# A change to a kernel

A Trainium2 kernel in raw Bass for eight cores. Each change is traced through the code before it is run; then its result is given, and at the end why.

## The inputs

From the reference program:

~~~python
D_MODEL = 1024
BATCH = 8
SEQ = 2048
DEPTH = 4
DEC_BATCH = 128
DEC_SEQ = 4
PAST_LEN = 16384
PAGE_SIZE = 128
N_MIXERS = 4
D_FF = 2816
FFN_HALF = 0.5
EPS = 1e-6
CONV_A_WIDTH = 31
CONV_B_WIDTH = 3
GMLP_WIDTH = D_MODEL
CHUNK = 128
C_HEADS = 8
C_HEAD_DIM = GMLP_WIDTH // C_HEADS
POOL_WINDOWS = (2, 4, 8, 16)
POOL_GROUPS = len(POOL_WINDOWS)
POOL_GROUP_DIM = D_MODEL // POOL_GROUPS
POOL_PAD = max(POOL_WINDOWS) - 1
kernel_name = "hybrid_conv_gmlp_pool_decoder_step"
def setup_inputs(seed: int = 0) -> dict:
    key = jax.random.key(seed)
    ks = jax.random.split(key, 26)
    def nrm(k, shape, scale):
        return jax.random.normal(k, shape, jnp.float32) * scale
    D = D_MODEL
    return {
        "x_prompt": nrm(ks[0], (BATCH, SEQ, D), 1.0),
        "x_sample": nrm(ks[1], (DEC_BATCH, DEC_SEQ, D), 1.0),
        "state_conv_a": nrm(ks[2], (DEC_BATCH, CONV_A_WIDTH - 1, D), 0.5),
        "state_conv_b": nrm(ks[3], (DEC_BATCH, CONV_B_WIDTH - 1, D), 0.5),
        "state_pool": nrm(ks[4], (DEC_BATCH, POOL_PAD, D), 1.0),
        "norm_g": 1.0 + nrm(ks[5], (DEPTH, 6, D), 0.05),
        "ffn_w_in": nrm(ks[6], (DEPTH, 2, D, 2 * D_FF), D ** -0.5),
        "ffn_w_down": nrm(ks[7], (DEPTH, 2, D_FF, D), D_FF ** -0.5),
        "a_w_in": nrm(ks[8], (D, 2 * D), D ** -0.5),
        "a_conv_w": nrm(ks[9], (CONV_A_WIDTH, D), CONV_A_WIDTH ** -0.5),
        "a_conv_b": nrm(ks[10], (D,), 0.02),
        "a_ln_g": 1.0 + nrm(ks[11], (D,), 0.05),
        "a_ln_b": nrm(ks[12], (D,), 0.02),
        "a_w_out": nrm(ks[13], (D, D), D ** -0.5),
        "b_w_in": nrm(ks[14], (D, 3 * D), D ** -0.5),
        "b_conv_w": nrm(ks[15], (CONV_B_WIDTH, D), CONV_B_WIDTH ** -0.5),
        "b_w_out": nrm(ks[16], (D, D), D ** -0.5),
        "c_w_in": nrm(ks[17], (D, 2 * GMLP_WIDTH), D ** -0.5),
        "c_ln_g": 1.0 + nrm(ks[18], (GMLP_WIDTH,), 0.05),
        "c_ln_b": nrm(ks[19], (GMLP_WIDTH,), 0.02),
        "c_ws": nrm(ks[20], (C_HEADS, CHUNK, CHUNK), CHUNK ** -0.5),
        "c_bs": 1.0 + nrm(ks[21], (C_HEADS, CHUNK), 0.1),
        "c_w_out": nrm(ks[22], (GMLP_WIDTH, D), GMLP_WIDTH ** -0.5),
        "d_w_group": nrm(ks[23], (POOL_GROUPS, POOL_GROUP_DIM, POOL_GROUP_DIM), POOL_GROUP_DIM ** -0.5),
        "d_scale": 1.0 + nrm(ks[24], (D,), 0.1),
    }
~~~

## The kernel

This version passes the check below. Parts that the changes do not touch are left out, as marked.

~~~python
import contextlib
import heapq
import numpy as np
import concourse.bass as bass
import concourse.mybir as mybir
from concourse.bass_utils import run_bass_kernel_spmd
F32 = mybir.dt.float32
BF16 = mybir.dt.bfloat16
AF = mybir.ActivationFunctionType
ALU = mybir.AluOpType
NCORES = 8
D = 1024
# ... lines 13 to 24 left out
CT = 256
# ... lines 26 to 28 left out
STAGES = [('F', 0, 0), ('M', 0, 0), ('F', 0, 1), ('F', 1, 0), ('M', 1, 0), ('F', 1, 1),
          ('F', 2, 0), ('M', 2, 0), ('F', 2, 1), ('F', 3, 0), ('F', 3, 1)]
NSTG = len(STAGES)
# ... lines 32 to 37 left out
class Eng:
# ... lines 39 to 43 left out
    def wait_ge(self, sem, v):
        if self.e is None or self.seen.get(id(sem), 0) >= v:
            return
        self.seen[id(sem)] = v
        self.e.wait_ge(sem, v)
# ... lines 49 to 76 left out
class Sig:
# ... lines 78 to 81 left out
        self.at = {}
    def up(self, key, by=1):
        self.n += by
        self.at[key] = self.n
        return self.sem, by
    def of(self, key, strict=True):
        assert not strict or key in self.at, (self.name, key)
        return self.sem, (self.at[key] if strict else self.at.get(key, 1))
# ... lines 90 to 93 left out
        self.P = 64 if self.split else 128
# ... lines 95 to 98 left out
class Cols:
    def __init__(self, idx, off, npr, ns, toks):
        self.idx, self.off, self.npr, self.ns, self.toks = idx, off, npr, ns, toks
        self.n = npr + ns
        self.sl = slice(off, off + self.n)
def group_tiles(g):
    toks = list(range(8)) + ([8] if g == 0 else [])
    mix = [Cols(0, 0, 384, 0, [0, 1, 2]), Cols(1, 384, 384, 0, [3, 4, 5]), Cols(2, 768, 256, NS if g == 0 else 0, [t for t in toks if t > 5])]
    ffn = mix if g == 0 else [Cols(0, 0, 512, 0, [0, 1, 2, 3]), Cols(1, 512, 512, 0, [4, 5, 6, 7])]
    return toks, mix, ffn
def build_plan():
    plan = []
    srcs = []
    def cast(key, spec):
        plan.append((key, 'cast', len(srcs)))
        srcs.append(spec)
    for i, (kind, l, s) in enumerate(STAGES):
        if kind == 'M' and l == 0:
            for q in range(4):
                cast(('ai', q, 0), ('in', 'a_w_in', q * 256))
                cast(('ai', q, 1), ('in', 'a_w_in', D + q * 256))
            for j in range(2):
                for key in (('W', 2 * j), ('W', 2 * j + 1), ('C', j), ('F', j)):
                    plan.append((key, 'lent', None))
            for j in range(2, 4):
                plan.append((('F', j), 'lent', None))
            for kb in range(4):
                cast(('ao', kb), ('row', 'a_w_out', kb))
        elif kind == 'M' and l == 1:
            for q in range(4):
                for part in (2, 1, 0):
                    cast(('bi', q, part), ('in', 'b_w_in', part * D + q * 256))
# ... lines 131 to 140 stand in the diff
            for q in range(NQ):
                if i == KD and q == 8:
                    for j in range(2):
                        plan.append((('sp32', j), 'raw', ('sp', j)))
                    for j in range(2):
                        plan.append((('sphl', j), 'lent', None))
                cast(('fi', i, q, 0), ('ffi', l, s, q * 256))
                cast(('fi', i, q, 1), ('ffi', l, s, DFF + q * 256))
            if i == KD:
                for j in range(2):
                    plan.append((('dw32', j), 'raw', ('dw', j)))
                plan.append((('ds', 0), 'raw', ('ds', 0)))
                plan.append((('dwb', 0), 'lent', None))
            for kb in range(NQ):
                cast(('fd', i, kb), ('ffd', l, s, kb))
                if i == KD and kb == 5:
                    plan.append((('lo', 0), 'lent', None))
                    plan.append((('hi', 0), 'lent', None))
                    plan.append((('gpm', 0), 'raw', ('g', 3 * 6 + 3)))
                    plan.append((('gpf', 0), 'raw', ('g', 3 * 6 + 4)))
# ... lines 161 to 163 left out
        self.big, self.nbytes, self.top = big, nbytes, 0
    def at(self, off, shape, dt):
        n = int(np.prod(shape))
        nb = n * (4 if dt == F32 else 2)
        assert off % 4 == 0 and nb % 4 == 0 and off + nb <= self.nbytes, ("SBUF", off, nb, self.nbytes)
        v = self.big[:, off // 4:(off + nb) // 4]
        if dt != F32:
            v = v.bitcast(dt)
        names = "abcde"[:len(shape)]
        if len(shape) > 1:
            v = v.rearrange("p (%s) -> p %s" % (" ".join(names), " ".join(names)), **{names[i]: shape[i] for i in range(len(shape) - 1)})
        return v
# ... lines 176 to 184 left out
class Order:
    def __init__(self):
        self.heap = []
        self.n = 0
    def add(self, task, at=None):
        t = next(task, None) if at is None else at
        if t is not None:
            self.n += 1
            heapq.heappush(self.heap, (t, self.n, task))
    def upto(self, t):
        while self.heap and self.heap[0][0] <= t:
            due, n, task = heapq.heappop(self.heap)
            self.add(task)
    def play(self):
        self.upto(1e18)
def build_program():
# ... lines 201 to 204 left out
        return nc.dram_tensor(name, shape, F32, kind="ExternalInput").ap()
    def dout(name, shape):
        return nc.dram_tensor(name, shape, F32, kind="ExternalOutput").ap()
# ... lines 208 to 232 left out
    with contextlib.ExitStack() as st:
# ... lines 234 to 239 left out
        big = st.enter_context(nc.sbuf_tensor("big", [128, SB_BYTES // 4], F32))
# ... lines 241 to 312 left out
        SLOT, PREV, DUE, REL, LDV = {}, {}, {}, {}, {}
        HOLDS = []
        pet, BK, COL, BUF, XNS = {}, {}, {}, {}, {}
        ORD = {}
        strict = [False]
        def at(s, key):
            return sig(s).of(key, strict[0])
        def up(s, key, by=1):
# ... lines 321 to 325 left out
        def slot_at(key, shape, dt=BF16, off=0):
            return A.at(ring0 + SLOT.get(key, 0) * SLOT_BYTES + off, shape, dt)
        def loaded(key):
            return sig(land_sig(key)).of(key, strict[0])
        def land_sig(key):
            return RAW[key[1]] if key[1] in RAW else 'ld%d' % SLOT.get(key, 0)
        def prev(key):
            return [at(*x) for x in PREV.get(key, ())]
# ... lines 334 to 337 left out
        def via(k, t):
            i = k % NSTG
            kind, l, s = STAGES[i]
            if t == 8:
                return 'pe'
            if kind == 'M' and l == 0:
                return 'pe'
            if kind == 'M' and l == 2:
                return 'pe' if t < 3 else 'dma'
            if kind == 'M':
                return 'dma'
            return 'pe' if t >= 7 else 'dma'
        def kseq(k, t):
            return sum(len(groups[x // NSTG][0]) for x in range(k)) + groups[k // NSTG][0].index(t)
        C_SQ, C_RS, C_H, C_SQ2, C_RS2, C_X, C_T, C_XN = 0.2, 1.6, 2.8, 4.1, 5.5, 6.7, 8.2, 8.9
        def silu_time(k, ct, c):
            return pet[('ln', k, ct)] + 0.2 + (2.6 if ct != 's' else 0.9) * (1 + c // 4) + 0.5 * (c % 4)
        XR_ITEMS = {}
# ... lines 356 to 377 stand in the diff
            def bank(key, free_by, n=1):
                if n == 2 and P.ptr % 2:
                    P.ptr = (P.ptr + 1) % 8
                b = P.ptr
                P.ptr = (P.ptr + n) % 8
                for i in range(n):
                    for x in P.own[b + i]:
                        e.wait_ge(*at(*x))
                    P.own[b + i] = free_by
# ... lines 387 to 390 left out
            def xn_wait(k, toks):
                for t in toks:
                    while (k, t) not in XNS:
                        due, n, task = heapq.heappop(P.bg.heap)
                        P.t = max(P.t, due)
                        P.bg.add(task)
                    s, T = XNS[(k, t)]
                    P.t = max(P.t, T)
                    e.wait_ge(*at(s, (k, t)))
            def chan_group(out, wv, c0, nt):
                for kc in range(8):
                    m = e.matmul(out, lhsT=wv[:, kc, c0:c0 + 128], rhs=xn[:, kc, nt.sl], start=(kc == 0), stop=(kc == 7))
                P.t += 8 * cost(nt.n)
# ... lines 404 to 410 stand in the diff
                out = bk(b).bitcast(BF16)
                for c in range(tk.w // 128):
# ... lines 413 to 416 left out
                XNS[(k, t)] = ('ac_xn', P.t + 1.5)
            def chain_out(k, t, T, last=False):
# ... lines 419 to 425 stand in the diff
                else:
                    XNS[(k2, t)] = ('tr%d' % (kseq(k2, t) % 3), Tx + 4.5)
# ... lines 428 to 430 left out
            def ffn_in(k):
# ... lines 432 to 435 left out
                for q, n in in_order(k, nts, lead):
                    nt = nts[n]
                    if i == KD and g == 0 and (q, n) == (NQ - 1, 0):
                        P.bg.add(past_sums(g))
                    for j in (2 * q, 2 * q + 1):
                        P.bg.upto(P.t)
                        xn_wait(k, nt.toks)
                        for part, s in ((0, 'pe_gate'), (1, 'pe_up')):
# ... lines 444 to 449 left out
                            REL[key] = (P.t, [(s, (k, n, j))])
                        ORD[k].append((n, j))
            def tok_tile(k, t, lhs, keys, ready, last):
                tk = TOK[t]
                P.bg.upto(P.t)
# ... lines 455 to 457 left out
                for kb, key in enumerate(keys):
                    ready(kb)
                    e.wait_ge(*loaded(key))
                    wv = slot_at(key, [2, D])
                    for kc in (2 * kb, 2 * kb + 1):
# ... lines 463 to 466 left out
                    if kb == len(keys) - 1:
                        m.then_inc(*up('pe_tok', (k, t)))
                        mark(('tok', k, t))
                    elif last:
                        m.then_inc(*up('pe_wd', key))
                    if last:
                        REL[key] = (P.t, [('pe_tok', (k, t))] if kb == len(keys) - 1 else [('pe_wd', key)])
            def ffn_down(k):
                g, i = divmod(k, NSTG)
                toks, _, nts = groups[g]
                keys = [(g, 'fd', i, kb) for kb in range(NQ)]
                final = k == NK - 1
                if i == KD:
                    for key in (('dw32', 0), ('dw32', 1), ('ds', 0)):
                        REL[(g,) + key] = (P.t + 10.0, [('dv_dwb', k)])
                    if g == 0:
                        for j in range(2):
                            REL[(g, 'sp32', j)] = (P.t - 15.0, [('dv_sphl', j)])
                for t in toks[:-1] if final else toks:
                    n = next(x.idx for x in nts if t in x.toks)
                    def ready(kb):
                        for j in (2 * kb, 2 * kb + 1):
                            e.wait_ge(*at('dv_g', (k, n, j)))
                    tok_tile(k, t, lambda kc, tk: gb[:, kc, tk.sl], keys, ready, t == toks[-1])
                    if i == KD:
                        P.bg.add(pool_mixer(k, t, P.t))
                    else:
# ... lines 494 to 499 stand in the diff
                P.bg.upto(P.t)
                b = bank(('tok', k, t), [], 2)
                for hf in range(2):
                    for kb, key in enumerate(keys):
                        for j in (2 * kb, 2 * kb + 1):
# ... lines 505 to 507 left out
                        for kc in (2 * kb, 2 * kb + 1):
# ... lines 509 to 512 left out
                for key in keys:
                    REL[key] = (P.t, [])
            def mixer_a(k):
                g = k // NSTG
# ... lines 517 to 524 stand in the diff
                            key = (g, 'ai', c // 2, part)
                            b = bank((s, k, nt.idx, c), [('ac_sg', (k, nt.idx, c)) if part else ('dv_glu', (k, nt.idx, c))])
                            e.wait_ge(*loaded(key))
                            m = chan_group(bk(b)[:, 0:nt.n], slot_at(key, [8, 256]), (c % 2) * 128, nt)
                            m.then_inc(*up(s, (k, nt.idx, c)))
                            mark((s, k, nt.idx, c))
                            REL[key] = (P.t, [(s, (k, nt.idx, c))])
                        ORD[k].append((nt.idx, c))
                def conv(i):
                    ct, hf, si = items[i]
                    x = i % NXB[g]
                    n = CT if ct != 's' else NS
                    for c in item_cs(items[i]):
                        P.bg.upto(P.t)
                        b = bank(('cv', k, ct, c), [('ac_cv', (k, ct, c)), ('dv_cv', (k, ct, c))])
                        e.wait_ge(*at('xr%d' % x, (k, i)))
                        if ct != 's':
                            e.wait_ge(*at('dv_xr', (k, i)))
                        e.wait_ge(*at('dv_W', (k, c // 2)))
                        wv = slot_at((g, 'W', c // 2), [64, 32])
                        for r in range(8):
                            for q in range(4):
                                if ct == 's':
                                    rhs = xrs[x][:, q, c % 2, r * 64:r * 64 + 64]
                                else:
                                    rhs = xr[x][:, q, c % 4, 4 * r:4 * r + CT]
                                m = e.matmul(bk(b)[32 * q:32 * q + 32, 0:n], lhsT=wv[:, (c % 2) * 32 + r * 4 + q, :], rhs=rhs, start=(r == 0), stop=(r == 7))
                        P.t += 8 * (n / 2400.0 + 0.0145)
                        m.then_inc(*up('pe_cv', (k, ct, c)))
                        mark(('cv', k, ct, c))
                        mark(('cvi', k, i))
                    for w in range(4):
                        REL[(g, 'W', w)] = (P.t, [('pe_cv', (k, ct, c))])
                    if ct != 's' or si % 2 == 1:
                        P.bg.add(stats(ct, hf), P.t + 2.2)
                def stats(ct, hf):
                    nb = 2 if ct != 's' else 1
                    Pn = 128 if ct != 's' else NS
                    ch = half_no(ct, hf)
                    cbv = slot_at((g, 'C', ch % 2), [4, CT if ct != 's' else NS])
# ... lines 565 to 573 left out
                    m.then_inc(*up('pe_st', (k, ct, hf)))
                    P.t += 0.06 * 8 * nb
                    mark(('st', k, ct, hf))
                    REL[(g, 'C', ch % 2)] = (P.t, [('pe_st', (k, ct, hf))])
# ... lines 578 to 583 left out
                    for i, c0 in enumerate((nb, 4)):
                        for kk in range(nb):
                            m = e.matmul(bk(b)[:, i * 256 + kk * 128:i * 256 + kk * 128 + Pn], lhsT=L[0:Pn, c0 + kk:c0 + kk + 1].broadcast_to([Pn, 128]),
# ... lines 587 to 594 left out
                    if ct >= 2:
                        for h2 in range(2):
                            REL[(g, 'F', 2 * (ct % 2) + h2)] = (T, [('ac_ln', (k, ct, 4 * h2 + 3))])
                keys = [(g, 'ao', kb) for kb in range(4)]
                def outs(ts):
                    for t in ts:
                        ct = 's' if t == 8 else t // 2
                        while (k, ct) not in normed:
                            due, n, task = heapq.heappop(P.bg.heap)
                            P.t = max(P.t, due)
                            P.bg.add(task)
                        P.bg.upto(silu_time(k, ct, 0))
                        def ready(kb):
                            P.t = max(P.t, silu_time(k, ct, 2 * kb + 1) + 0.7)
# ... lines 609 to 631 stand in the diff
                ORD[k] = []
                order = [(q, n) for n in range(3) for q in range(2)] + [(q, n) for q in (2, 3) for n in range(3)]
                for q, n in order:
                    nt = nts[n]
                    for c in (2 * q, 2 * q + 1):
                        P.bg.upto(P.t)
                        xn_wait(k, nt.toks)
                        for part, s, free in ((2, 'pe_bx', 'ac_sg'), (1, 'pe_bc', 'dv_z'), (0, 'pe_bb', 'dv_yb')):
# ... lines 640 to 645 left out
                            REL[key] = (P.t, [(s, (k, n, c))])
                        ORD[k].append((n, c))
                T0 = P.t - 7.0
                keys = [(g, 'bo', kb) for kb in range(4)]
                for t in toks:
                    n = next(x.idx for x in nts if t in x.toks)
                    def ready(kb):
                        e.wait_ge(*at('dv_yb', (k, n, 2 * kb)))
# ... lines 654 to 660 stand in the diff
                ORD[k] = []
                vkeys = [(g, 'cv', kb) for kb in range(4)]
                okeys = [(g, 'co', kb) for kb in range(4)]
                def vpart(nt):
                    for t in nt.toks:
                        tk = TOK[t]
                        P.bg.upto(P.t)
                        xn_wait(k, [t])
                        b = bank(('v', k, t), [('ac_v', (k, t))], 2)
                        for kb, key in enumerate(vkeys):
                            e.wait_ge(*loaded(key))
                            wv = slot_at(key, [2, D])
                            for kc in (2 * kb, 2 * kb + 1):
# ... lines 674 to 676 left out
                            if kb < 3 and t == toks[-1]:
                                m.then_inc(*up('pe_wd', key))
                                REL[key] = (P.t, [('pe_wd', key)])
                        m.then_inc(*up('pe_v', (k, t)))
                        mark(('v', k, t))
                        REL[vkeys[3]] = (P.t, [('pe_v', (k, t))])
                def upart(nt):
                    for c in range(8):
                        key = (g, 'cu', c // 2)
                        P.bg.upto(P.t)
# ... lines 687 to 691 left out
                        REL[key] = (P.t, [('pe_u', (k, nt.idx, c))])
                def spart(nt):
                    for hh in range(8):
                        P.bg.upto(P.t)
                        b = bank(('s', k, nt.idx, hh), [('dv_s', (k, nt.idx, hh))])
                        for t in nt.toks:
                            e.wait_ge(*at('dv_vh', (k, t)))
                            v = vh[BUF.get(('vh', k, t), 0)]
# ... lines 700 to 707 left out
                def outs(ts):
                    for t in ts:
                        n = next(x.idx for x in nts if t in x.toks)
                        def ready(kb):
                            e.wait_ge(*at('dv_us', (k, n, 2 * kb)))
                            e.wait_ge(*at('dv_us', (k, n, 2 * kb + 1)))
                        tok_tile(k, t, lambda kc, tk: xn[:, kc, tk.sl], okeys, ready, t == toks[-1])
                        chain_out(k, t, P.t)
# ... lines 716 to 722 left out
                T0 = P.t
                upart(nts[2])
# ... lines 725 to 731 stand in the diff
                for j in range(2):
                    e.wait_ge(*at('dv_sphl', j))
# ... lines 734 to 742 left out
                for j in range(2):
                    REL[(g, 'sphl', j)] = (P.t, [('pe_sp', 0)])
            def pool_mixer(k, t, T):
# ... lines 746 to 757 left out
                for c in range(8):
                    g4 = c // 2
                    cs = slice(c * 128, (c + 1) * 128)
                    if tk.split:
                        ln, ch = tk.parts[c // 4][0], slice((c % 4) * 128, (c % 4) * 128 + 128)
                        e.matmul(dp[:, c * 128:c * 128 + 64], lhsT=hi[ln, ch], rhs=Bn[ln, g4, :], start=True, stop=False)
                        m = e.matmul(dp[:, c * 128:c * 128 + 64], lhsT=lo[ln, ch], rhs=Bn[ln, g4, :], start=False, stop=True)
                    elif first:
                        x32 = tmp[BUF.get(('x32', k, t), 0)]
# ... lines 767 to 781 left out
                e.wait_ge(*at('dv_dwb', k))
# ... lines 783 to 791 left out
                T2 = P.t + C_T
                if t == groups[g][0][-1]:
                    for nm in ('lo', 'hi', 'dwb'):
                        REL[(g, nm, 0)] = (P.t, [('pe_dm', (k, t))] + ([('dhs', k)] if g + 1 < NG and nm != 'dwb' else []))
                    for nm in ('gpm', 'gpf'):
                        REL[(g, nm, 0)] = (T2, [('dv_x', (k + 1, t))])
# ... lines 798 to 811 left out
            def setup_bs():
# ... lines 813 to 815 left out
                M = tmp[1]
                m = e.matmul(bk(b)[:, 0:64], lhsT=M[0:16, 0:128], rhs=M[0:16, 0:64], start=True, stop=True)
# ... lines 818 to 824 stand in the diff
            P.bg.add(setup_bs())
            for k in range(NK):
                kind, l, s = STAGES[k % NSTG]
                mark(('stage', k))
                if kind == 'F':
                    ffn_in(k)
                    mark(('down', k))
# ... lines 832 to 834 left out
            P.bg.play()
# ... lines 836 to 841 left out
        def h_ready(k2, t):
            if k2 % NSTG == 0:
                return 'x%d' % t, (k2, t)
            return ('dd_h' if (k2 - 1) % NSTG == KD else 'dv_h'), (k2 - 1, t)
        def h_time(k2, t):
            return pet[('x', k2, t)] - (C_T - C_SQ2)
        def xbuf(k2, t):
            return kseq(k2, t) % 3
# ... lines 850 to 853 left out
        def act_program(e):
            O = Order()
            sg_free, gate_free = {}, {}
            rot = {3: 0, 2: 0}
            def sg_take(key, n):
# ... lines 859 to 861 left out
                for (w2, i2), x in gate_free.items():
                    if w2 != w or i2 == i:
                        e.wait_ge(*at(*x))
# ... lines 865 to 871 stand in the diff
                if 'junk' in sg_free:
                    e.wait_ge(*at(*sg_free['junk']))
# ... lines 874 to 879 left out
            def pre(k2, t):
                tk = TOK[t]
                yield h_time(k2, t)
                e.wait_ge(*at(*h_ready(k2, t)))
                square(h[:, t, 0:tk.w], t, ('r2', k2, t), 'ac_sq2', (k2, t))
                if ('xt', k2, t) in pet:
                    yield pet[('xt', k2, t)] + 0.3
                    e.wait_ge(*at('pe_x', (k2, t)))
                    bb = bk(BK[('x', k2, t)]).bitcast(BF16)
# ... lines 889 to 892 left out
                    e.activation(out=o_, in_=i_, func=AF.Copy).then_inc(*up('ac_xn', (k2, t)))
# ... lines 894 to 923 left out
            def a_state(k):
                for c in range(8):
                    yield pet[('pe_av', k, 0, c)] + 8.0
# ... lines 927 to 929 left out
            def a_sample(k):
                for c in range(8):
                    yield pet[('pe_av', k, 2, c)] + 1.6
# ... lines 933 to 935 left out
            def a_tail(k):
                yield pet[('pe_av', k, 2, 7)] + 3.0
                e.wait_ge(*at('dv_glf', 7))
                e.activation(out=gluf[:, :, 0:30], in_=gluf[:, :, 0:30], func=AF.Copy, scale=0.5).then_inc(*up('ac_glf', 0))
            def a_conv(k, it):
                g = k // NSTG
                ct, hf, si = it
                n = CT if ct != 's' else NS
                ch = half_no(ct, hf)
                cbv = slot_at((g, 'C', ch % 2), [4, n])
# ... lines 946 to 957 stand in the diff
                    e.activation(out=cbv[:, c - 4 * hf, 0:n], in_=ps, func=AF.Identity, bias=vT[:, c, V_ACB:V_ACB + 1]).then_inc(*up('ac_cv', (k, ct, c)))
            def a_silu(k, ct):
                g = k // NSTG
                n = CT if ct != 's' else NS
                c0 = 1024 if ct == 's' else ct * CT
                for c in range(8):
# ... lines 964 to 966 left out
                    e.activation(out=xn[:, c, c0:c0 + n], in_=fv[:, c % 4, 0:n], func=AF.Silu,
# ... lines 968 to 1056 left out
            for k in range(NK):
                kind, l, s = STAGES[k % NSTG]
# ... lines 1059 to 1089 left out
        def dve_program(e):
# ... lines 1091 to 1118 left out
            def pre(k2, t):
# ... lines 1120 to 1128 left out
                e.wait_ge(*at('po_r2', (k2, t)))
                if k2 and (k2 - 1) % NSTG == KD:
                    e.wait_ge(*loaded(((k2 - 1) // NSTG, 'gpf', 0)))
                    gp = slot_at(((k2 - 1) // NSTG, 'gpf', 0), [D], F32)
                else:
                    e.wait_ge(*at('gr', k2 - 1) if k2 else at('ac_g0', 0))
# ... lines 1135 to 1158 left out
            def post_last(k, t):
# ... lines 1160 to 1171 left out
                c0, c1 = col(('rl', 0)), col(('rl', 1))
                e.scalar_tensor_tensor(out=c0, in0=c0, scalar=4.0 * EPS, in1=c1, op0=ALU.add, op1=ALU.add).then_inc(*up('dv_rsl', 0))
                yield pet[('lasth', 1)] + 2.5
                e.wait_ge(*at('po_rl', 0))
                for i in range(2):
                    e.wait_ge(*at('dv_tl', i))
                    e.scalar_tensor_tensor(out=tmp[x][:, hs[i]], in0=tmp[x][:, hs[i]], scalar=c0, in1=h[:, t, hs[i]], op0=ALU.mult, op1=ALU.add).then_inc(*up('dv_hl', i))
            def ffn(k):
# ... lines 1180 to 1182 left out
                for x, (n, j) in enumerate(ORD[k]):
                    nt = nts[n]
                    yield pet[('pe_up', k, n, j)] + 0.15
                    if x == 0 and prior[0] == 'M':
                        if prior[1] == 0:
                            e.wait_ge(*at('osap', 0) if g == NG - 1 else at('osan', 0))
                        elif prior[1] == 1 and g == 0:
                            e.wait_ge(*at('osbn', 0))
                        elif prior[1] == 2 and g == 0:
# ... lines 1192 to 1194 left out
                    w, i = BUF.get(('sg', k, n, j), (3, 0))
# ... lines 1196 to 1205 left out
                    e.tensor_copy(out=glub[:, :, 0:30], in_=glu_halo[:, :, :]).then_inc(*up('dv_gpad', ('h', k)))
                e.memset(glub[:, :, 30 + GP:32 + GP], 0.0).then_inc(*up('dv_gpad', k))
# ... lines 1208 to 1214 stand in the diff
                    e.wait_ge(*at('po_set', 'ss3'))
                    e.tensor_tensor(out=slot_at((g, 'W', i), [64, 32]), in0=sstack.unsqueeze(1).broadcast_to([128, 64, 32]),
                                    in1=wex[:, i * 64:(i + 1) * 64].unsqueeze(2).broadcast_to([128, 64, 32]), op=ALU.mult).then_inc(*up('dv_W', (k, i)))
            def a_glu(k):
                g = k // NSTG
                nts = groups[g][1]
                for n, c in ORD[k]:
                    nt = nts[n]
                    yield pet[('pe_av', k, n, c)] + 0.15
                    e.wait_ge(*at('pe_av', (k, n, c)))
                    e.wait_ge(*at('ac_sg', (k, n, c)))
                    w, i = BUF.get(('sg', k, n, c), (3, 0))
                    s = sg3[i]
                    ps = bk(BK[('pe_av', k, n, c)])
# ... lines 1229 to 1235 left out
            def a_halo(k):
                g = k // NSTG
                yield pet[('pe_av', k, 2, 7)] + 1.5
                e.wait_ge(*at('dv_glu', (k, 2, 7)))
                e.tensor_copy(out=glu_halo[:, :, :], in_=glub[:, :, GP:GP + 30]).then_inc(*up('dv_halo', g))
            def a_replica(k, i):
                g = k // NSTG
                ct, hf, si = XR_ITEMS[g][i]
# ... lines 1244 to 1272 left out
                    e.tensor_scalar(out=fv[:, c % 4, 0:n], in0=bk(BK[('cv', k, ct, c)])[:, 0:n], scalar1=vT[:, c, V_ACB:V_ACB + 1], scalar2=None,
                                    op0=ALU.add).then_inc(*up('dv_cv', (k, ct, c)))
            def a_norm(k, ct):
# ... lines 1276 to 1282 left out
                e.wait_ge(*at('pe_st', (k, ct, 0)))
# ... lines 1284 to 1286 left out
                e.wait_ge(*at('pe_st', (k, ct, 1)))
# ... lines 1288 to 1442 left out
            def d_past(k):
                g = k // NSTG
                for j, n in enumerate((128, 112)):
                    yield pet[('down', k)] - 18.5 + 2 * j
                    e.wait_ge(*at('ac_sph', j))
                    hl = slot_at((g, 'sphl', j), [2, D])
                    e.tensor_tensor(out=hl[0:n, 1, :], in0=slot_at((g, 'sp32', j), [D], F32)[0:n, :], in1=hl[0:n, 0, :], op=ALU.subtract).then_inc(*up('dv_sphl', j))
            def d_weights(k):
                g = k // NSTG
                yield pet[('down', k)] + 3.0
                for s in prev((g, 'dwb', 0)):
                    e.wait_ge(*s)
                dwb = slot_at((g, 'dwb', 0), [4, 2, 256])
                e.wait_ge(*loaded((g, 'ds', 0)))
                for i in range(2):
                    e.wait_ge(*loaded((g, 'dw32', i)))
                    wv = slot_at((g, 'dw32', i), [2, 2, 256], F32)
                    for gi in range(2):
                        gg = 2 * i + gi
                        m = e.tensor_tensor(out=dwb[:, gg, :, :], in0=wv[:, gi, :, :],
                                            in1=slot_at((g, 'ds', 0), [D], F32)[:, gg * 256:(gg + 1) * 256].unsqueeze(1).broadcast_to([128, 2, 256]), op=ALU.mult)
                        yield pet[('down', k)] + 3.0 + 1.0 * gg
                m.then_inc(*up('dv_dwb', k))
            def d_tile(k, t):
                g = k // NSTG
                tk = TOK[t]
# ... lines 1469 to 1481 left out
                yield T + C_T + 1.1
# ... lines 1483 to 1568 left out
            for k in range(NK):
                kind, l, s = STAGES[k % NSTG]
# ... lines 1571 to 1602 left out
        def xr_waits(e, k, i):
            g = k // NSTG
            ct, hf, si = XR_ITEMS[g][i]
# ... lines 1606 to 1616 left out
            if i >= NXB[g]:
                p = XR_ITEMS[g][i - NXB[g]]
# ... lines 1619 to 1621 left out
        def xr_piece(k, i, s_, q):
            g = k // NSTG
            ct, hf, si = XR_ITEMS[g][i]
# ... lines 1625 to 1632 left out
        def pool_program(e):
            O = Order()
# ... lines 1635 to 1639 left out
                e.tensor_tensor(out=s, in0=s, in1=nhalf[0:s.shape[0], 0:n], op=ALU.pow).then_inc(*up(name, key))
            def loads():
# ... lines 1642 to 1648 stand in the diff
                        e.wait_ge(*at('x%d' % (0, 0, 3, 3, 6, 6, 6, 7)[i], (0, (0, 0, 3, 3, 6, 6, 6, 7)[i])))
                    if key in HELD:
                        e.wait_ge(*at(*HELD[key]))
# ... lines 1652 to 1717 left out
        outs = {}
        def sp_program(e):
            O = Order()
            outs.clear()
            def store(name, key, out, in_):
                e.dma_start(out=out, in_=in_).then_inc(*up(name, key, 16))
                outs[name] = key
# ... lines 1725 to 1750 left out
            def norm_rows(k):
                g, i = divmod(k, NSTG)
                kind, l, s = STAGES[i]
                r0 = 6 * l
                if kind == 'M':
                    rows = r0 + 3, r0 + 4
                elif s == 0:
                    rows = r0 + 1, r0 + 2
                else:
                    rows = r0 + 5, (r0 + 6 if l < 3 else 0)
# ... lines 1761 to 1767 stand in the diff
                        e.wait_ge(*at('dv_x32', (k - 1, t)))
                    else:
# ... lines 1770 to 1777 left out
            def pre(k2, t):
                if (k2, t) in XNS and XNS[(k2, t)][0][0:2] == 'tr':
                    yield pet[('x', k2, t)]
                    e.wait_ge(*at('dv_x', (k2, t)))
                    e.dma_start(out=xn[:, :, TOK[t].sl], in_=xmb[xbuf(k2, t)][0:128, :], transpose=True).then_inc(*up('tr%d' % xbuf(k2, t), (k2, t), 16))
            def final(k, t):
# ... lines 1784 to 1786 left out
                if k == NK - 1 and t == last_tok(k):
                    x = BUF.get(('dv_tmp', k, t), 0)
# ... lines 1789 to 1793 left out
                i = BUF.get(('dv_tmp', k, t), 0)
# ... lines 1795 to 1800 left out
            def raw(key, kind, arg):
                yield DUE[key]
# ... lines 1803 to 1895 left out
            for k in range(NK):
                kind, l, s = STAGES[k % NSTG]
                g = k // NSTG
                O.add(norm_rows(k))
                if (kind, l) == ('M', 0):
                    for i in range(len(XR_ITEMS[g])):
                        O.add(a_replica(k, i))
                    O.add(a_out(k))
                elif (kind, l) == ('M', 1):
                    O.add(b_out(k))
                elif (kind, l) == ('M', 2) and g == 0:
# ... lines 1907 to 1911 left out
            for name, key in outs.items():
                e.wait_ge(*at(name, key))
        HELD, LAND = {}, {}
        def place_loads():
# ... lines 1916 to 1919 left out
            for key, kind, arg in plan:
                f, s = heapq.heappop(free)
# ... lines 1922 to 1938 stand in the diff
                heapq.heappush(free, (T, s))
            for (x, g), keys in together.items():
# ... lines 1941 to 1970 left out
def _weight_stream(W):
    plan1, srcs = build_plan()
    out = np.empty((len(srcs), 128, SLOT_EL), np.float32)
    def cols(w, c0):
        return w.reshape(8, 128, -1)[:, :, c0:c0 + 256].transpose(1, 0, 2).reshape(128, SLOT_EL)
# ... lines 1976 to 1987 left out
def kernel(x_prompt, x_sample, state_conv_a, state_conv_b, state_pool,
# ... lines 1989 to 2026 left out
    def get(i, name, shape):
        return np.asarray(R[i][name], dtype=np.float32).reshape(shape)
# ... lines 2029 to 2042 left out
~~~

## The check

Each version is built for the chip and then run in the instruction-level simulator with its race detector on. The run must end, and the outputs must be finite and agree with the reference within bounds. A version can fail by a data race, a semaphore race, a deadlock, NaN or inf, wrong values, a read of memory that it has not written, or a refusal by the build. The simulator fills memory that was never written with NaN and refuses most reads of bytes that still belong to an earlier tile. The race detector takes semaphore waits and drains, with what follows from them, as order. Queue order serves between TensorE's matmuls and transposes, except in the row-tile case below; on another engine it does not order a compute instruction's write after an earlier compute instruction's read, whatever the distance. It also counts as data races, when nothing orders them, two engines on one PSUM bank and 32-partition quadrant, reads included; two matmuls from different row tiles of one tiling mode into one bank and quadrant; and two Pool instructions in which different Q7 cores both read or both write the same 16 partitions, the cores being counted from each operand's start partition. A wait on an engine's compute instruction covers its earlier compute instructions. Most reads of SBUF or PSUM bytes last written under another tensor's name are refused, padding included.

## Change 1, to the kernel above

~~~diff
--- before.py
+++ after.py
@@ -131,10 +131,10 @@
             for kb in range(4):
                 cast(('bo', kb), ('row', 'b_w_out', kb))
         elif kind == 'M':
+            for kb in range(4):
+                cast(('cv', kb), ('rowv', 'c_w_in', kb))
             for q in range(4):
                 cast(('cu', q), ('in', 'c_w_in', q * 256))
-            for kb in range(4):
-                cast(('cv', kb), ('rowv', 'c_w_in', kb))
             for kb in range(4):
                 cast(('co', kb), ('row', 'c_w_out', kb))
         else:
@@ -356,22 +356,26 @@
         for g in range(NG):
             it = [(ct, hf, None) for ct in range(GP // CT) for hf in range(2)]
             if g == 0:
-                it += [('s', i // 2, i) for i in range(4)]
+                it = it[0:5] + [('s', 0, 0)] + it[5:6] + [('s', 0, 1), ('s', 1, 2)] + it[6:7] + [('s', 1, 3)] + it[7:8]
             XR_ITEMS[g] = it
         NXB = {0: 2, 1: 3}
         def item_cs(it):
             ct, hf, si = it
             return [2 * si, 2 * si + 1] if ct == 's' else list(range(4 * hf, 4 * hf + 4))
+        def half_before(g, ct, hf):
+            cts = [x[0] for x in XR_ITEMS[g] if x[1] == hf]
+            return cts[cts.index(ct) - 1]
         def half_no(ct, hf):
             return 2 * (GP // CT) + hf if ct == 's' else 2 * ct + hf
         class Pe:
             t = 0.0
+            lastx = 0.0
             ptr = 0
             own = {}
             bg = None
         def pe_program(e):
             P = Pe()
-            P.t, P.ptr, P.own, P.bg = 17.0, 0, {b: [] for b in range(8)}, Order()
+            P.t, P.lastx, P.ptr, P.own, P.bg = 17.0, 0.0, 0, {b: [] for b in range(8)}, Order()
             XNS.clear()
             HOLDS.clear()
             normed = set()
@@ -404,7 +408,7 @@
                 return m
             def transposes(k, t):
                 tk = TOK[t]
-                yield pet.get(('x', k, t), P.t)
+                yield pet[('x', k, t)] + (4.0 if t == 8 else 1.0)
                 b = bank(('x', k, t), [('ac_xn', (k, t))])
                 e.wait_ge(*at('dv_x', (k, t)))
                 x = xmb[kseq(k, t) % 3]
@@ -419,7 +423,8 @@
                 if k % NSTG == NSTG - 1 and (k // NSTG == NG - 1 or t == 8):
                     return
                 k2 = k + 1
-                Tx = T + C_T + (10.0 if k % NSTG == NSTG - 1 else 0.0)
+                Tx = max(T + C_T + (10.0 if k % NSTG == NSTG - 1 else 0.0), P.lastx + 4.2)
+                P.lastx = Tx
                 pet[('x', k2, t)] = Tx
                 if via(k, t) == 'pe':
                     P.bg.add(transposes(k2, t))
@@ -494,6 +499,8 @@
                         chain_out(k, t, P.t)
                 if final:
                     last_tile(k, toks[-1], keys)
+                elif i == NSTG - 1:
+                    HOLDS.append((P.t - 8.0, P.t + 9.0, 'x7', k + 1, 7))
             def last_tile(k, t, keys):
                 tk = TOK[t]
                 n = 1
@@ -517,8 +524,8 @@
                 toks, nts, _ = groups[g]
                 items = XR_ITEMS[g]
                 ORD[k] = []
-                def proj(nt):
-                    for c in range(8):
+                def proj(nt, c0, c1):
+                    for c in range(c0, c1):
                         P.bg.upto(P.t)
                         xn_wait(k, nt.toks)
                         for part, s in ((1, 'pe_ag'), (0, 'pe_av')):
@@ -609,23 +616,36 @@
                             e.wait_ge(*at('ac_ln', (k, ct, 2 * kb + 1)))
                         tok_tile(k, t, lambda kc, tk: xn[:, kc, tk.sl], keys, ready, t == toks[-1])
                         chain_out(k, t, P.t)
-                proj(nts[0])
-                proj(nts[1])
+                proj(nts[0], 0, 8)
+                proj(nts[1], 0, 4)
                 conv(0)
+                proj(nts[1], 4, 8)
                 conv(1)
-                proj(nts[2])
+                proj(nts[2], 0, 2)
                 conv(2)
+                proj(nts[2], 2, 5)
                 conv(3)
-                outs([0, 1])
+                proj(nts[2], 5, 8)
                 conv(4)
+                outs([0])
                 conv(5)
-                outs([2, 3])
-                conv(6)
-                conv(7)
-                outs([4])
-                for i in range(8, len(items)):
-                    conv(i)
-                outs(toks[5:])
+                outs([1])
+                if g == 0:
+                    conv(6)
+                    outs([2])
+                    conv(7)
+                    conv(8)
+                    outs([3])
+                    conv(9)
+                    conv(10)
+                    outs([4])
+                    conv(11)
+                    outs([5, 8, 6, 7])
+                else:
+                    conv(6)
+                    outs([2])
+                    conv(7)
+                    outs([3, 4, 5, 6, 7])
             def mixer_b(k):
                 g = k // NSTG
                 toks, nts, _ = groups[g]
@@ -654,7 +674,7 @@
                         e.wait_ge(*at('dv_yb', (k, n, 2 * kb + 1)))
                     tok_tile(k, t, lambda kc, tk: yb_b[:, kc, tk.sl], keys, ready, t == toks[-1])
                     chain_out(k, t, P.t)
-                HOLDS.append((T0, pet[('x', k + 1, toks[-1])] + 2.0, k + 1, 7))
+                HOLDS.append((T0, pet[('x', k + 1, toks[-1])] + 2.0, XNS[(k + 1, 7)][0], k + 1, 7))
             def mixer_c(k):
                 g = k // NSTG
                 toks, nts, _ = groups[g]
@@ -725,7 +745,7 @@
                 outs([0, 1])
                 spart(nts[2])
                 outs(toks[2:])
-                HOLDS.append((T0, pet[('x', k + 1, toks[-1])] + 2.0, k + 1, 7))
+                HOLDS.append((T0, pet[('x', k + 1, toks[-1])] + 2.0, XNS[(k + 1, 7)][0], k + 1, 7))
             def past_sums(g):
                 yield P.t
                 b = bank('sp', [('ac_ss', 0)])
@@ -818,7 +838,7 @@
                 m.then_inc(*up('pe_set', 'bs'))
             start_tasks()
             for t in groups[0][0]:
-                Tf = (19.0, 20.5, 22.0, 27.0, 29.0, 31.0, 35.0, 37.0, 38.5)[t]
+                Tf = (17.5, 19.2, 20.9, 27.0, 29.0, 31.0, 35.0, 37.0, 38.5)[t]
                 pet[('x', 0, t)] = Tf
                 P.bg.add(transposes(0, t))
             P.bg.add(setup_tc())
@@ -865,7 +885,7 @@
                 BUF[('sg',) + key] = (w, i)
                 return (sg2w if w == 2 else sg3)[i][:, 0:n], (w, i)
             def first():
-                yield 13.0
+                yield 13.5
                 e.wait_ge(*at('pe_g0', 0))
                 e.activation(out=gpre, in_=bk2(BK['g0']), func=AF.Copy).then_inc(*up('ac_g0', 0))
             def junk_free(name, key):
@@ -946,12 +966,11 @@
                 sqv = slot_at((g, 'C', ch % 2), [4, n], BF16, 2048)
                 for c in item_cs(it):
                     yield pet[('cv', k, ct, c)] + 0.15
-                    if ch < 2:
+                    if ct == 0:
                         for s in prev((g, 'C', ch)):
                             e.wait_ge(*s)
                     else:
-                        pc, ph = ((ch - 2) // 2, ch % 2)
-                        e.wait_ge(*at('pe_st', (k, pc, ph)))
+                        e.wait_ge(*at('pe_st', (k, half_before(g, ct, hf), hf)))
                     e.wait_ge(*at('pe_cv', (k, ct, c)))
                     ps = bk(BK[('cv', k, ct, c)])[:, 0:n]
                     e.activation(out=sqv[:, c - 4 * hf, 0:n], in_=ps, func=AF.Square, bias=vT[:, c, V_ACB:V_ACB + 1])
@@ -1208,7 +1227,7 @@
             def a_weights(k):
                 g = k // NSTG
                 for i in range(4):
-                    yield pet[('pe_av', k, 0, 2 * i)] + 1.0
+                    yield pet[('pe_av', k, 0, 4)] + 4.0 * i
                     for s in prev((g, 'W', i)):
                         e.wait_ge(*s)
                     e.wait_ge(*at('cst', 0))
@@ -1642,7 +1661,7 @@
                 for i, (key, kind, arg) in enumerate(plan):
                     if kind != 'cast':
                         continue
-                    yield DUE[key]
+                    yield max(DUE[key], (4.0, 4.0, 20.0, 20.0, 30.0, 30.0, 30.0, 30.0)[i] if i < 8 else 31.0)
                     for s in prev(key):
                         e.wait_ge(*s)
                     if i < 8:
@@ -1761,7 +1780,7 @@
                 need = groups[(k - 1) // NSTG][0] if k else []
                 now = groups[g][0]
                 T = max([pet[('x', k, t)] for t in now] + [pet[('tok', k - 1, t)] for t in need])
-                yield T + 0.3
+                yield T + 12.0
                 for t in need:
                     if (k - 1) % NSTG == KD:
                         e.wait_ge(*at('dv_tmp', (k - 1, t)))
@@ -1922,17 +1941,17 @@
                 SLOT[key] = s
                 PREV[key] = back[s]
                 if kind != 'lent':
-                    t = max(t, f + 0.3)
-                    for a, b, k2, t2 in HOLDS:
+                    t = max(t, f + 0.3, d - 4.0)
+                    for a, b, s2, k2, t2 in HOLDS:
                         if a <= t < b:
                             t = b
-                            HELD[key] = XNS[(k2, t2)][0], (k2, t2)
+                            HELD[key] = s2, (k2, t2)
                     x = land_sig(key)
                     count[x] = count.get(x, 0) + 16
                     sig(x).at[key] = count[x]
                     if kind == 'raw':
                         together.setdefault((x, key[0]), []).append(key)
-                    d = max(t + 1.5, d) + (4.2 if kind == 'cast' else 2.5)
+                    d = max(t + 2.0, d) + (3.2 if kind == 'cast' else 2.5)
                     LAND[key] = d
                 DUE[key] = max(t, f)
                 T, back[s] = REL[key]
~~~

### Trace

1. The diff, in order.
   - Plan for mixer C: the `cv` loads move ahead of `cu`. This touches ring slots and `ld` semaphores.
   - `XR_ITEMS[0]`: the four 's' items now sit among the prompt items, which affects buffers `xr`/`xrs`, `i % 2`.
   - `half_before`: names the previous user of a `C` half.
   - `Pe.lastx` and `transposes`/`chain_out`: planned times only.
   - `ffn_down` adds a HOLD on `x7`. The HOLDS tuples grow to five fields.
   - `proj(nt, c0, c1)`: half projections. The conv/outs schedule of mixer A is rewritten and ends with `outs([5, 8, 6, 7])` for g = 0.
   - Start times `Tf`, `first`, `a_weights`, the first loads and `norm_rows`: times only.
   - `a_conv`: wait on the `C` half through `half_before`.
   - `place_loads`: unpacking and spacing of loads.

2. The plan hunk. `vpart` reads `vkeys`, which are `cv`, and `upart` reads `cu`. Each matmul block still has `e.wait_ge(*loaded(key))`, and slots come from `heapq.heappop(free)` in plan order with `PREV[key] = back[s]`. The order changes which slot is used, not who waits. Closed by those waits.

3. `XR_ITEMS[0]` by hand. Items are 0 (0,0), 1 (0,1), 2 (1,0), 3 (1,1), 4 (2,0), 5 ('s',0,0), 6 (2,1), 7 ('s',0,1), 8 ('s',1,2), 9 (3,0), 10 ('s',1,3), 11 (3,1). The g = 0 schedule calls conv 0 to 11 once each, and the g = 1 schedule calls 0 to 7 once each. Count agrees.
   Does any item read GLU not yet projected? Items 2 and 3 (columns 256 to 511) need channels 0-3 and 4-7 of `nts[0]` and `nts[1]`. All of these come before `conv(1)` ends. Items 4 and later follow `proj(nts[2], 5, 8)`. The samples in item 5 need all of `nts[2]`, which is also done. The PE order holds no cycle here. The replica waits are in left-out lines, `p = XR_ITEMS[g][i - NXB[g]]` being the visible start.

4. `half_before`, hf 0: `cts` = [0, 1, 2, 's', 's', 3]. For 's', index 3 gives 2; for 3, index 5 gives 's'. hf 1 has the same list. Is `pe_st (k, 's', 0)` raised before ct 3 waits on it? `stats('s', 0)` is queued when si = 1 (item 7) at P.t + 2.2. `conv(8)` takes about 0.7 us of planned time, and `outs([3])` carries P.t further, so `P.bg.upto(P.t)` at `conv(9)` emits it ahead of conv 9. ACT's wait before overwriting the half therefore has a producer earlier on PE. For ct 0 the branch is `prev((g, 'C', ch))`, with ch 0 or 1. Ordered.

5. `C` release. `REL[(g, 'C', ch % 2)]` is overwritten by the last stats call, which is ct 3 for both halves (items 9 and 11). Each slot is thus released after its last reader. `W` is released by the last conv, item 11, whose `pe_cv` comes after all earlier convs in PE order. Closed.

6. The `xmb` buffer with tile 8 moved. `kseq(k, t) % 3` uses the position in `toks`: within a stage tile 5 has 5, tile 8 has 8, tile 6 has 6, tile 7 has 7. Tiles 5 and 8 share a buffer, and 8 is still the next user after 5. Tiles 6 and 7 keep their own. No index changes.

7. The order [5, 8, 6, 7] and the weight release. `group_tiles(0)` gives `toks = list(range(8)) + [8]`, so `toks[-1]` is 8. The unchanged call is `tok_tile(k, t, lambda kc, tk: xn[:, kc, tk.sl], keys, ready, t == toks[-1])`. `last` means "last reader of the `ao` slots". Trips:
   - t = 0 to 5: `last` False, no release.
   - t = 8: `last` True. For kb 0 to 2, `m.then_inc(*up('pe_wd', key))` and `REL[key] = (P.t, [('pe_wd', key)])`; for kb 3, `REL[key] = (P.t, [('pe_tok', (k, 8))])`.
   - t = 6, then 7: `last` False. They still read `wv = slot_at(key, [2, D])` for all four `ao` slots and leave `REL` alone.
   Before the change the tail was `toks[5:]` = 5, 6, 7, 8, so tile 8 really was last. Now two whole tiles read the slots after their release.

8. Does anything else hold the next load of those slots? `place_loads` does `T, back[s] = REL[key]` and pushes the slot as free at T. The next taker gets `PREV` = [pe_wd of that key], or for kb 3 [pe_tok of tile 8], and `loads()` waits only on `prev(key)` and, if held, `HELD`. The visible HOLDS come from mixers B and C and the group's last FFN, not mixer A.
   PE waits of tiles 6 and 7 on `loaded(key)` concern the old load, already seen, so they cannot hold the new one off.

9. Could Pool's queue order it by accident, through Pool's `po_r2` work for tiles 6 and 7 placed before the load? Estimate with conv 11 ending at 0. Tile 5 ends near 3.5 and tile 8 near 7, since ct 's' is normalised earlier, so `ao` is free at about 4 to 7. Tiles 6 and 7 first pass `silu_time(k, 3, ...)`: stats at 2.2, then the norm, then about 7 us more, giving tile 6 near 13 to 16.5 and tile 7 ending near 20. The four `W` slots and C1 go first at about 3.2 us each, so the first `ao` slot is taken near 14, before Pool would reach tile 7's `po_r2`. With that estimate the DMA write is issued with only tile 8's count behind it, and the reads of tile 7, likely tile 6 too, are unordered with it. The ring size is left out, so a long backlog could hide it, but the printed lines order nothing.

10. The rest. `outs` for g = 1 ends at 7 = `toks[-1]`: sound. `XNS[(k + 1, 7)][0]` is now taken at append time, after `chain_out` for 7 set it. `x7` with key (k + 1, 7) is the group's input load, which `h_ready` names the same way. `a_weights` moves times only; conv still waits on `dv_W`. Time hunks change issue order but keep their waits.

11. Weighing. The riskiest place is step 7: a weight load, as a DMA, may overwrite an `ao` slot while tiles 6 and 7 still stream it through the array. The only semaphore waited on here counts tile 8. Wrong values could also follow, but the detector would meet the unordered write first. The forecast is a data race on the ring slots in mixer A of the first group.

Verdict before the run: it fails with a data race (chance of passing: 12 in 100).

### Result

The version failed with a data race.

~~~text
RaceCondition: Single-core race (core 0)
WRITE(big) without proper synchronization with prior op READ(big) which is PE instruction #3522, but this WRITE is only synchronized with PE instructions through #3521. The current op is SDMA packets on SWDGE queue 0 (qPoolDynamic) engines 0,1,2,3,4,5,6,7,8,9,10,11,12,13,14,15 (#57 on engine 0).
Prior Instruction I-4000 :  PE Matmult out=[dt.float32@ps2_set:[[1024, 128], [1, 512]]] in=[dt.bfloat16@big_set+57712:[[106416, 128], [1, 512]], dt.bfloat16@big_set+41584:[[106416, 128], [1, 128]]] start_tensor_calc=True stop_tensor_calc=False tile_size=(128, 128) tile_position=(0, 0) 
Current Instruction I-43942 :  PL DMACopy out=[dt.bfloat16@big_set+57712:[[106416, 128], [1, 2048]]] in=[dt.float32@wst_set+14417920:[[2048, 128], [1, 2048]]] queue=qPoolDynamic mode=Copy oob_is_err=True cce_op=AluOpType.bypass single_packet=False ant_dge_precooked=False  update:S[ld4]+=16
~~~

## Trying a fix

Step 7 found it. PE #3522 reads the `ao` slot at `big_set+57712`; its `[1, 128]` stationary operand is wider than sample tile 8, so it belongs to tile 6 or 7. The write takes source 14417920 / (128 * 2048) = 55, the next stage's `('fi', 2, 5, 0)`.

~~~diff
--- before.py
+++ after.py
@@ -615,5 +615,5 @@
                             P.t = max(P.t, silu_time(k, ct, 2 * kb + 1) + 0.7)
                             e.wait_ge(*at('ac_ln', (k, ct, 2 * kb + 1)))
-                        tok_tile(k, t, lambda kc, tk: xn[:, kc, tk.sl], keys, ready, t == toks[-1])
+                        tok_tile(k, t, lambda kc, tk: xn[:, kc, tk.sl], keys, ready, t == 7)
                         chain_out(k, t, P.t)
                 proj(nts[0], 0, 8)
~~~

Both groups end mixer A with tile 7, so `pe_wd` and `pe_tok` now follow the last read of each `ao` slot, still once per key. The release and its planned time move together, and the next loads come later. The new risk is a wait cycle from that shift; a fault in the left-out lines that assume tile 8 comes last could also have been hidden. Passing remains likelier. Chance of passing: 80 in 100.

The patched version deadlocked.

~~~text
DeadlockException: Deadlock detected!
simulate(): machine quiescent with 5 timeline(s) still parked — deadlock:
  Core 0: PE waits for PL, PL waits for DVE, DVE waits for PE.
  Core 0: PE is stuck at I-15203 (EventSemaphore, just before kernel.py:470): ld3 (Sem167) is 272 and must be >= 288. PL I-44650 (DMACopy, kernel.py:1671) would add 16, but comes 2 instructions after I-44648, where PL is stuck; 22 more instructions would add to it.
  Core 0: PL is stuck at I-44648 (EventSemaphore, just before kernel.py:1659): dv_rs (Sem219) is 81 and must be >= 82. DVE I-39806 (TensorScalarPtr, kernel.py:1132) would add 1, but comes 3 instructions after I-39803, where DVE is stuck; 104 more instructions would add to it.
[cut]
~~~

### A second try, on top of the first

The race is gone, and a deadlock it probably hid shows. `dv_rs` has 186 increments, the tiles of all stages but the last; 81 is nine stages of nine, so the 82nd likely belongs to `KD`'s tile 0. PE waits in a `tok_tile` for `ld3` 288, and PL would issue that load after waiting for `dv_rs`; DVE's own wait is cut. The plan there holds 19 entries from `dw32` to the last `fd`. The ring is likely 16 slots, so three `fd` loads await the slots freed at `P.t + 10.0`. Before the change all three were due at 10.3. The added `d - 4.0` puts the second near 11.5 and the third near 14.7, past tile 0's sum near 11. Freeing slots earlier leaves the third near 11.1, so those loads need exemption.

~~~diff
--- before.py
+++ after.py
@@ -1942,5 +1942,5 @@
                 PREV[key] = back[s]
                 if kind != 'lent':
-                    t = max(t, f + 0.3, d - 4.0)
+                    t = max(t, f + 0.3, 0.0 if key[1:3] == ('fd', KD) else d - 4.0)
                     for a, b, s2, k2, t2 in HOLDS:
                         if a <= t < b:
~~~

The `fd` loads of `KD` fall due 0.3 after their slots are free, as in the passing kernel, so Pool issues them before it waits for tile 0's sum, in both groups. No semaphore count changes, and `prev` still guards each slot. The risks are the estimated ring size and a similar late load in the second group, where mixer A has a new schedule and the `x7` hold is new. Passing is somewhat likelier. Chance of passing: 68 in 100.

The patched version passed the check.

The run confirms both edits together; it was not made on a chip. Releasing the `ao` slots at tile 7 cures the race and keeps `outs([5, 8, 6, 7])`. The term `d - 4.0` is dropped for `KD`'s eleven `fd` loads in both groups. Their pacing is not wholly gone, so "fall due 0.3 after their slots are free" is too simple: `t` carries over from load to load, `d` still grows with each of them, and the loads `gpm` and `gpf`, planned after block 5, are still paced and pass their time on to the later blocks. The 186 increments of `dv_rs` fit all 187 tiles of the 22 stages less the very last tile, not less the whole last stage. The ring size and the times near tile 0's sum are guesses at left-out lines. "need exemption" says too much: moving the `+ 3.0` of `d_weights` and `P.t + 10.0` earlier together might also serve.

## Why change 1 failed

The rule is in the code: unless a hold covers it, a ring slot's next load waits for the slot's old readers only through `PREV`, the entries its last key left in `REL`. Before the change tile 8 ran last, so `t == toks[-1]` marked the true last reader.

The second rule is about the queue. A planned time sets where an instruction stands among Pool's. A load that PE needs before it can finish a tile must stand in front of the Pool work that waits, through DVE, for that tile. Otherwise PE, Pool and DVE wait in a circle. The passing kernel kept `KD`'s late `fd` loads in front only by their due times; `d - 4.0` spaced them out.

A chip is exposed to the race as well: by the Trainium skill's architecture page, unsynchronised concurrent access is a real hazard, and here a load may overwrite weights still being read.

The trace in hindsight. Step 7 decided the first result: the tile that releases the `ao` slots is no longer the last to read them. Step 8 rightly found that no hold covers the gap.

Step 9 rested on an estimate, since the ring size is left out. The result settles its doubt: the backlog did not hide the load. The order reached past tile 8's `pe_wd` for block 0, so Pool had order from a later PE instruction than that one; whether tile 6 or only tile 7 was exposed stays open.

Step 10 holds that the time hunks keep their waits, which does not settle whether the new issue order can close a circle. The deadlock showed only once the race was gone. Steps 3 and 6 lean partly on left-out replica and `xmb` lines; the patched version keeps the new conv order and the order of tiles, and it passed.

To carry over. When a change reorders the readers of a shared weight slot, find the condition that marks the last reader and check that it still names the tile that runs last. Here it compared with the final list element, not with the order of issue. When a change only moves planned times, check also that each load still stands ahead of the queue's waits for work that needs that load.
